# A change to a kernel

A Trainium2 kernel in raw Bass. Each change is traced through the code before it is run; then its result is given, and at the end why.

## The inputs

From the reference program:

~~~python
D_MODEL = 1024
BATCH = 1
SEQ = 512
DEPTH = 1
GRID_W = 64
CTX_LEN = 256
N_MIXERS = 4
EPS = 1e-6
N_MOD = 6
FNET_GROUPS = 4
FNET_GROUP_DIM = D_MODEL // FNET_GROUPS
NA_HEADS = 16
NA_HEAD_DIM = D_MODEL // NA_HEADS
NA_WIN_ROWS = 8
NA_WIN_COLS = 16
SG_CHUNK = 128
SG_GROUPS = 4
SG_DIM = D_MODEL
SG_GROUP_DIM = SG_DIM // SG_GROUPS
ATT_HEADS = 16
ATT_KV_HEADS = 4
ATT_GROUP = ATT_HEADS // ATT_KV_HEADS
ATT_HEAD_DIM = D_MODEL // ATT_HEADS
ATT_Q_BLOCK = 128
ROPE_THETA = 10000.0
FFN_DIM = 2816
FFN_CONV = 3
CONV_WIDTH = D_MODEL
CONV_K = 3
RET_HEADS = 4
RET_QK_DIM = D_MODEL // RET_HEADS
RET_V_DIM = 2 * RET_QK_DIM
RET_QK = RET_HEADS * RET_QK_DIM
RET_V = RET_HEADS * RET_V_DIM
CHUNK = 128
ROPE_BASE = 10000.0
D_FF = -(-8 * D_MODEL // (3 * 256)) * 256
IN_SIZES = (CONV_WIDTH, CONV_WIDTH, CONV_WIDTH, RET_QK, RET_QK, RET_V, RET_V, D_MODEL, D_MODEL)
N_IN = sum(IN_SIZES)
_drawn_inputs = setup_inputs
def setup_inputs(seed=0):
    out = dict(first_inputs(seed))
    for name, value in second_inputs(seed + 1).items():
        if name != "x":
            out[name + "_2"] = value
    return out
def setup_inputs(seed=0):
    import zlib
    import numpy as np
    out = dict(_drawn_inputs(seed))
    spreads = {}
    factors = {'b_mod': 3.503,
     'g_norm_mix': 8.0,
     'g_norm_ffn': 6.199,
     'b_ffn_conv': 21.598,
     'g_ret_2': 3.775}
    for name, (base, spread) in spreads.items():
        noise = np.random.default_rng([zlib.crc32(name.encode()), seed]).standard_normal(out[name].shape)
        drawn = base * np.exp(spread * noise) if base else spread * noise
        out[name] = jnp.asarray(drawn.astype(out[name].dtype))
    for name, factor in factors.items():
        out[name] = (out[name] * factor).astype(out[name].dtype)
    return out
~~~

## The kernel

This version passes the check below. Parts that the changes do not touch are left out, as marked.

~~~python
from contextlib import ExitStack
import numpy as np
import concourse.bass as bass
from concourse import mybir
P = 128
D = 1024
T = 512
KT = D // P
TT = T // P
FF = 2816
FT = FF // P
GROUP = 256
HEADS, QK, V = 4, 256, 512
QT, VT = QK // P, V // P
EPS = 1e-6
PANEL = 8 * P
RAW, SPLIT = 4, 2
# ... lines 18 to 20 left out
SHIFT_POOL = 4
# ... lines 22 to 25 left out
PAIR = 2
# ... lines 27 to 30 left out
REL = T + (TT - 1) * P
EIGHT = 6
SEVENS = FT - EIGHT
UP = 0
DN = [UP + PAIR * EIGHT, 0]
MIX = DN[0] + 2 * DOWN
EIGHT_GATES = 6
EIGHT_MIX = 6 + EIGHT_GATES
HEAD0 = MIX + EIGHT_MIX
KEPT = HEADS - 1
HEAD1 = HEAD0 + 2 * QT + KT
HEADP = 2 * QT + VT
HEAD3 = HEAD1 + (KEPT - 1) * HEADP
ROUT = HEAD3 + HEADP + VT
WO = ROUT + VT
DN[1] = WO + KT
SEVEN = [UP + PAIR * EIGHT, WO + KT, HEAD0]
START = [EIGHT, 0, 0, 0, 0]
STORES = KEPT * VT // PAIR
MIXES = (5 * KT - EIGHT_MIX) // PAIR + STORES
# ... lines 51 to 57 left out
HALF = T // 2
# ... lines 59 to 67 left out
XC, GB, GC, WQ, WK, WV, GSW, GA, GR = np.cumsum([0, D, D, D, D, D, 2 * D, 2 * D, D]).tolist()
# ... lines 69 to 79 left out
S_CONV, S_RET, S_MERGE, S_Q, S_K, S_V, S_S = 0, 0, 4, 8, 10, 12, 16
# ... lines 81 to 150 left out
def down_joined(f, j, what):
    at = {"u": 1, "w": 2, "v": 3, "x": 4, "c1": 6, "c2": 8}
# ... lines 153 to 155 left out
def v_at(base, order, u, what, half=1):
# ... lines 157 to 163 left out
def tables():
# ... lines 165 to 172 left out
    rope = np.stack([np.cos(ang), np.sin(ang)])
# ... lines 174 to 176 left out
def build(nc, t, out):
    F32, F32R = mybir.dt.float32, mybir.dt.float32r
    ALU, ACT = mybir.AluOpType, mybir.ActivationFunctionType
    MUL, ADD, SUB = ALU.mult, ALU.add, ALU.subtract
    ds = bass.ds
    ctx = ExitStack()
    with ctx:
        def sb(name, shape, dt=F32):
            return ctx.enter_context(nc.sbuf_tensor(name, shape, dt))
        def sem(name):
            return ctx.enter_context(nc.semaphore(name))
# ... lines 188 to 191 left out
        with nc.sbuf_tensor("wide_hi_plain", [P, FT, T], F32) as wide_hi_plain:
            pass
        wide_hi = sb("wide_hi", [P, FT, T], F32R)
        with nc.sbuf_tensor("wide_lo_plain", [P, FT, T], F32) as wide_lo_plain:
            pass
        wide_lo = sb("wide_lo", [P, FT, T], F32R)
        with nc.sbuf_tensor("gates_r", [P, 2 * KT, T], F32R) as gates_r:
            pass
        gates = sb("gates", [P, 2 * KT, T])
# ... lines 201 to 205 left out
        tmp = sb("tmp", [P, 7, T])
        with nc.sbuf_tensor("rope_r", [P, 2, T], F32R) as rope_r:
            pass
        rope = sb("rope", [P, 2, T])
        decay = sb("decay", [P, REL])
# ... lines 211 to 214 left out
        small = sb("small", [P, 8, TT])
# ... lines 216 to 218 left out
        ps = ctx.enter_context(nc.psum_tensor("ps", [P, 8, T], F32))
# ... lines 220 to 233 left out
        value_plain = wide_lo_plain[:, S_V:S_V + TT, :]
        value_scrap = wide_hi_plain[:, S_V:S_V + TT, :]
# ... lines 236 to 248 left out
        def f32(ap):
            return ap.bitcast(F32)
# ... lines 251 to 277 left out
        V_BANKS = {F1: (4, 5), F2: (4, 5), F7: (6, 7), F4: (6, 7), F5: (0, 1), F6: (2, 3), F3: (2, 3)}
        def v_banks(form):
            b0, b1 = V_BANKS[form]
# ... lines 281 to 327 left out
        def down_moving(form, p, k):
# ... lines 329 to 333 left out
            return wide_hi[:, row, t_], wide_lo[:, row, t_]
# ... lines 335 to 340 left out
        def sum6_psum(p):
            return ps[:, 0 if is_first(p) else 6, :]
# ... lines 343 to 348 stand in the diff
            return ps[:, (4, 2)[o], :]
        def value_psum(o):
            return ps[:, (5, 3)[o], :]
        def raw_pair(p):
            slot = unit_slot(p[0] - 3, unit_of(p)) if p[0] >= 3 else (SEVEN[p[0]] + PAIR * p[2]) % RAW
            return [raw[:, slot + s, :] for s in range(PAIR)]
        def raw_pair_loaded(engine, p, s):
# ... lines 356 to 359 left out
            slot = (SEVEN[f] + PAIR * o) % RAW + s
            if f == 0:
                engine.wait_ge(raw_loaded[slot], FNET_LOADS + 16 + 16 * e)
            else:
                engine.wait_ge(raw_loaded[slot], FNET_LOADS + LOADS[0 if f == 2 else 1] + 16 + 16 * (SEVEN[f] // RAW + e + o))
# ... lines 365 to 419 left out
        chain, act_chain = sem("chain"), sem("act_chain")
# ... lines 421 to 451 left out
        v_kept_loaded, V_KEPT = shift_summed, SHIFT_POOL
# ... lines 453 to 459 left out
            sem(n) for n in ("mix_done", "mix_step", "mix_free", "mix_hi_made", "mix_ready"))
        gate_done, gate_scaled, gate_free = sem("gate_done"), sem("gate_scaled"), sem("gate_free")
# ... lines 462 to 468 stand in the diff
            sem(n) for n in ("o_done", "o_squared", "o_added", "o_summed", "o_std", "o_rstd"))
        gsw_done, gsw_scaled, gsw_silu, o_gated, ret_made, ret_hi_made, ret_ready = (
            sem(n) for n in ("gsw_done", "gsw_scaled", "gsw_silu", "o_gated", "ret_made", "ret_hi_made", "ret_ready"))
# ... lines 472 to 478 left out
        def _(sp):
# ... lines 480 to 483 left out
            w_out_r = t["w_r_out_2"].rearrange("(h k p) n -> p h k n", h=HEADS, k=VT)
            def panel(p, slot, src, blocks):
                if isinstance(p, int) and HEAD0 <= p < HEAD0 + RAW:
                    pair_free(pair_of(2, MIXES - 2 + (p - HEAD0) // PAIR), (p - HEAD0) % PAIR)
# ... lines 488 to 566 left out
            def seven_panels(f):
                sources = [w_up[:, :, 0:FF], w_up[:, :, FF:2 * FF]] if f == 0 else [view(t[n], KT) for n in ("w_ff_gate_2", "w_ff_up_2")]
                def load(p):
                    slot = (SEVEN[f] + PAIR * p[2]) % RAW
                    for s, source in enumerate(sources):
                        if isinstance(p[1], int):
                            sp.wait_ge(split_done, SEVEN[f] + (number(p) - START[f]) * PAIR + s - RAW + 1)
# ... lines 574 to 582 left out
            def value_weights(u, block, second, half):
# ... lines 584 to 593 left out
                c0 = WV + (2 * u + second) * V
                sp.dma_start(v_raw(block, second, half), w_in[:, k0:k0 + 2, c0:c0 + V]).then_inc(v_loaded(block, second, half), 16)
            def value_store(u, what):
                side = what[0] == "b"
                sp.wait_ge(v_joined, v_join_at(u, what))
                c = int(what[1]) * 2
                sp.dma_start(kept_values[2 * u + side][:, c:c + 2, :], kept_stage[side]).then_inc(v_stored[side], 16)
# ... lines 601 to 618 left out
            def down_units(f, name):
                for u in range(UNITS):
                    n = STRASSEN_UNITS.index(u) if u in STRASSEN_UNITS else None
                    j, k0, blocks = STD_UNITS[u] if n is None else (1 + n // 2, n % 2 * KT, KT)
                    for s in range(PAIR):
                        last = u - 2
                        if u < 2:
                            pair_free(pair_of(f, FT - 2 + u), s)
                        elif last in STD_UNITS:
                            sp.wait_ge(split_done, std_panel(f, last, s) + 1)
# ... lines 629 to 634 left out
            with sp.Fori(1, EIGHT // 2) as i:
# ... lines 636 to 640 left out
            sp.dma_start(rope[:, :, :], t["rope"].rearrange("s p n -> p s n")).then_inc(rope_loaded, 16)
            def w_in_tile(off, j):
                return w_in[:, :, off + j * P:off + (j + 1) * P]
            def mix_panels():
                tiles = [(off, j) for j in range(2) for off in (XC, GC, GB)] + [(GA, g) for g in range(EIGHT_GATES)]
                for u, (off, j) in enumerate(tiles):
# ... lines 647 to 655 left out
                        value_weights(1, 0, second, half)
                for second in (1, 0):
                    for half in range(2):
# ... lines 659 to 671 stand in the diff
                        slot = (SEVEN[2] + PAIR * p[2]) % RAW + s
                        if n < 2:
                            half = (SEVEN[2] + n * PAIR + s) % RAW // 2
# ... lines 675 to 681 left out
            def rel_table(h):
                if not isinstance(h, int) or h:
                    sp.wait_ge(s_decayed, h * TT)
                sp.dma_start(decay[:, :], t["relative"]).then_inc(rel_loaded, 16)
            def head_projections(h, base, b0):
                for u in range(2 * QT):
                    src = w_in[:, :, ds(h * QK + (WQ, WK)[u // QT] + (u % QT) * P, P)]
                    panel(base + u, (b0 + u) % RAW, src, KT)
            def head_gate(h, base, b0):
                for u in range(VT):
                    panel(base + u, (b0 + u) % RAW, w_in[:, :, ds(h * V + GSW + u * P, P)], KT)
            def ret_out(h, base, b0):
                for u in range(VT):
                    if isinstance(h, int):
# ... lines 696 to 720 left out
            sp.wait_ge(s_decayed, HEADS * TT)
            sp.dma_start(identity_late, t["identity"]).then_inc(rel_loaded, 16)
            for i in range(2):
                t_ = slice(i * HALF, (i + 1) * HALF)
                for m0, m1 in OUT_STORES:
# ... lines 726 to 729 left out
                    sp.dma_start(out[m0 * P:m1 * P, t_].rearrange("(k p) n -> p k n", p=P), gates[:, m0:m1, t_]).then_inc(out_stored, 16)
            sp.wait_ge(out_stored, 16 * 2 * len(OUT_STORES))
        @block.gpsimd
        def _(pool):
# ... lines 734 to 749 left out
            nc.gpsimd.tensor_tensor(flat(wide_lo, S_DFTD), raw[:, 2, :], f32(flat(wide_hi, S_DFTD)), SUB).then_inc(dft_split, 1)
# ... lines 751 to 791 left out
            def add5(p):
                v = raw_pair(p)[1]
                raw_pair_loaded(pool, p, 1)
                if not opening(p):
                    last = earlier(p)
                    pool.wait_ge(form_hi_made, counted(HI, last, F5 if is_first(last) else "copy"))
                    if is_first(last):
                        pool.wait_ge(form_lo_pool, counted(LO_POOL, last, F5))
# ... lines 800 to 824 left out
            def pool_periods(f, pairs):
                with pool.Fori(START[f] // 2, pairs // 2 - 1) as i:
# ... lines 827 to 829 left out
                pool.wait_ge(product_done, counted(PRODUCTS, pair_of(f, pairs - 1), F6))
            def value_lo(u, form):
                for half in range(2):
# ... lines 833 to 838 stand in the diff
                loads = FNET_LOADS + (LOADS[0] if pair0[0] else 0)
                last_split(before - 2, loads)
                if pair0[0] == 2:
# ... lines 842 to 859 left out
            with pool.Fori(DN[0] // RAW, SEVEN[2] // RAW) as i:
                for u in range(RAW):
                    split_more(i * RAW + u, i, u, FNET_LOADS + LOADS[0])
            pool_first(pair_of(2, 0))
# ... lines 864 to 872 stand in the diff
            add7(pair0)
            last_split(SEVEN[1] - 1, FNET_LOADS + LOADS[1])
# ... lines 875 to 921 left out
            for i in range(2):
                t_ = slice(i * HALF, (i + 1) * HALF)
                for m in range(OUT_POOL, KT):
                    pool.wait_ge(out_gained[i], m - OUT_POOL + 1)
                    pool.wait_ge(norm_std[3], 2 * i + 2)
                    nc.gpsimd.tensor_tensor(gates[:, m, t_], gates[:, m, t_], tmp[:, 2, t_], MUL).then_inc(out_made_pool[i], 1)
        @block.tensor
        def _(pe):
# ... lines 930 to 996 left out
            for m in range(KT):
                g, e = m // 2, m % 2
                for k in range(2):
                    c0 = k * 2 * GROUP + e * P
# ... lines 1001 to 1057 left out
            def seven_up(f):
# ... lines 1059 to 1066 left out
                def bank_free(form, p):
# ... lines 1068 to 1072 left out
                    elif begins(p) and f == 2 and form in (F1, F6):
                        pe.wait_ge(v_joined, v_join_at(V_UNITS - 1, "w" if form == F1 else "b0"))
# ... lines 1075 to 1094 left out
                def mix_bank_free(form, n):
                    kind, j = MIX_PAIRS[n - 2] if n >= 2 else (None, None)
                    value = form == F7
                    if n < 2:
                        if n:
                            pe.wait_ge(v_joined, v_join_at(V_UNITS - 1, "a1"))
                        else:
                            pe.wait_ge(v_joined, v_join_at(V_UNITS - 1, "a0"))
# ... lines 1103 to 1157 left out
            def token_sums(i, slots):
                for s, squares, stop in slots:
                    pe.wait_ge(res_squared[3], squares)
                    for b in range(2):
                        c0 = i * HALF + b * P
# ... lines 1163 to 1291 left out
            def value_unit(u):
                for form in V_ORDER:
                    if form == F1:
                        if u:
                            pe.wait_ge(v_joined, v_join_at(u - 1, "a0"))
                        else:
                            pe.wait_ge(gate_free, EIGHT_GATES - 2)
                    elif form == F7:
                        if u:
                            pe.wait_ge(v_joined, v_join_at(u - 1, "b0"))
# ... lines 1302 to 1305 left out
                    elif form == F6:
                        if u:
                            pe.wait_ge(v_joined, v_join_at(u - 1, "a1"))
# ... lines 1309 to 1333 left out
            last = pair_of(2, MIXES - 1)
            pe.wait_ge(joined, joined_at(last, "u"))
# ... lines 1336 to 1341 left out
            def head_projections(h, base):
                first_head = isinstance(h, int) and h == 0
                for u in range(2 * QT):
# ... lines 1345 to 1349 left out
                    elif u == 0:
                        pe.wait_ge(mid_free, h * KT)
# ... lines 1352 to 1355 left out
                    tile(ps[:, u, :], base + u, u % 2, act_hi, act_lo).then_inc(qk_done, 1)
            def scores(h):
                pe.wait_ge(rot_ready, h * 2 * QT + 2 * QT)
# ... lines 1359 to 1364 left out
            def attend(h):
                pe.wait_ge(v_ready, h * TT + TT)
                pe.wait_ge(mid_free, h * KT + QUAD)
                for e in range(VT):
                    sl = slice(e * P, (e + 1) * P)
                    for k in range(TT):
                        if e == 0:
                            pe.wait_ge(s_ready, h * TT + k + 1)
# ... lines 1373 to 1375 left out
            def head_gate(h, base):
                pe.wait_ge(mid_free, h * KT + KT)
# ... lines 1378 to 1383 left out
            def ret_out(h, base, tiles, last=False):
                ret_hi, ret_lo = (w[:, S_RET:S_RET + VT, :] for w in (wide_hi, wide_lo))
                if last:
                    pe.wait_ge(gsw_scaled, VT - 1)
                    pe.wait_ge(o_std, HEADS)
                    for m, k in [(m, k) for ks in (range(VT - 1), [VT - 1]) for m in range(2) for k in ks]:
# ... lines 1390 to 1393 left out
                        pe.wait_ge(ret_ready, h * VT + k + 1)
                        ins = product(ps[:, m, :], *w_block((base + m // 2) % 2, 2 * k + m % 2), ret_hi[:, k, :], ret_lo[:, k, :],
                                      k == 0, k == VT - 1, opens=m == 0 and k == 0)
                        if k == VT - 1:
                            ins.then_inc(mid_done, 1)
                for m in tiles:
# ... lines 1400 to 1406 stand in the diff
                for m in tiles:
# ... lines 1408 to 1414 stand in the diff
            conv_out(range(4))
            scores(0)
            conv_out(range(4, KT))
            attend(0)
            def later_head(h, base):
                head_projections(h, base)
                ret_out(h - 1, base + 2 * QT, range(4))
                scores(h)
                ret_out(h - 1, base + 2 * QT, range(4, KT))
                attend(h)
            with pe.Fori(1, KEPT) as h:
                later_head(h, h * HEADP + (HEAD1 - HEADP))
            later_head(KEPT, HEAD3)
            head_gate(KEPT, HEAD3 + HEADP)
            ret_out(HEADS - 1, ROUT, range(2, KT), last=True)
            for m in range(KT):
                if m >= 4:
                    pe.wait_ge(act_ready[2], m - 3)
                tile(ps[:, 4 + m % 4, :], WO + m, m % 2, wide_hi[:, S_MERGE:S_MERGE + KT, :], wide_lo[:, S_MERGE:S_MERGE + KT, :],
# ... lines 1434 to 1438 left out
        def _(act):
            do = nc.scalar.activation
            def hi_of(dst, src, made, **how):
                do(dst, src, ACT.Identity, **how).then_inc(made, 1)
# ... lines 1443 to 1446 left out
            def x_squares(a):
# ... lines 1448 to 1450 left out
                do(tmp[:, 5:7, :].rearrange("p s t -> p (s t)"), x_tok[:, a, :], ACT.Square,
                   accum_out=small[:, 0, a:a + 1]).then_inc(act_chain, 1)
                act.wait_ge(act_chain, a + 1)
                do(small[:, 1, a:a + 1], small[:, 0, a:a + 1], ACT.Sqrt, scale=1.0 / D, bias=eps[:, :]).then_inc(x_std, 1)
# ... lines 1455 to 1462 left out
            do(rope_flat, silu_psum, ACT.Identity).then_inc(silu_row_copied, 1)
# ... lines 1464 to 1469 left out
            for m in range(2):
                act.wait_ge(u_done, m + 1)
                do(u_tile(m), u_bank(m), ACT.Identity).then_inc(u_copied, 1)
# ... lines 1473 to 1482 left out
            def shift_sum(m):
                act.wait_ge(shift_product, m + 1)
                do(mod_early[:, m, :], mod_early[:, m, :], ACT.Identity, scale=float(T), bias=early_cols("b_mod", m, 1),
                   accum_out=shift_dc[:, m:m + 1]).then_inc(shift_summed, 1)
# ... lines 1487 to 1500 left out
            for m in range(KT):
# ... lines 1502 to 1504 left out
                do(f_sine(m), f_odd(m)[:, 0:T // 2], ACT.Identity).then_inc(f_q_copied, 1)
# ... lines 1506 to 1510 left out
            do(dc_column(act_hi), dc_psum, ACT.Identity).then_inc(dc_step, 1)
# ... lines 1512 to 1532 left out
            def std(n, dst, bank, tokens=slice(0, T), count=1):
                act.wait_ge(norm_summed[n], count)
                do(dst[:, tokens], ps[:, bank, tokens], ACT.Sqrt, scale=1.0 / D, bias=eps[:, :]).then_inc(norm_std[n], 1)
            def token_copies(f, k):
# ... lines 1537 to 1540 left out
                do(ps[:, bank + 1, halves[1]], f32(act_hi[:, QUAD + k, halves[1]]), ACT.Identity).then_inc(gained, 1)
# ... lines 1542 to 1554 left out
            def form_hi_of(form, p):
# ... lines 1556 to 1569 left out
                elif form in (F1, F6):
                    act.wait_ge(panel_used, SEVEN[p[0]] - 1)
# ... lines 1572 to 1590 left out
            def sum_copy(p):
# ... lines 1592 to 1602 left out
                do(sum5_psum, sum5(p), ACT.Identity).then_inc(form_hi_made, 1)
            def half_copy(p):
                act.wait_ge(product_done, counted(PRODUCTS, p, F1))
                if begins(p) and p[0] == 2:
                    act.wait_ge(v_joined, v_join_at(V_UNITS - 1, "a1"))
# ... lines 1608 to 1611 left out
                do(part_q1, product_out(F1, p[2]), ACT.Identity).then_inc(half_copied, 1)
# ... lines 1613 to 1642 left out
            def conv_centre(j, bank):
                act.wait_ge(mix_step, j * 5 + 2)
                do(conv_tile(j), bank, ACT.Identity, scale=col("w_conv_2", j + KT)).then_inc(mix_step, 1)
            def conv_hi(j, bank):
                act.wait_ge(mix_free, j + 1)
                hi_of(wide_hi[:, j + S_CONV, :], bank, mix_hi_made)
            def gate_sigmoid(g, bank):
                act.wait_ge(gate_scaled, g + 1)
                do(gates[:, g, :], bank, ACT.Sigmoid).then_inc(gate_free, 1)
            def kept_copy(j, banks):
# ... lines 1653 to 1656 left out
                for s, bank in enumerate(banks):
                    act.wait_ge(kept_scaled, KT + PAIR * j + s + 1)
                    do(kept_stage[j % 2][:, s, :], bank, ACT.Identity).then_inc(kept_copied, 1)
# ... lines 1660 to 1662 left out
                act.dma_start(kept_gates[PAIR * j // VT][:, e:e + PAIR, :], kept_stage[j % 2]).then_inc(kept_stored[j % 2], 16)
            def kept_load(h):
                for i in range(2):
# ... lines 1666 to 1672 stand in the diff
                    return
                (kind, j), o = MIX_PAIRS[n], n % 2
                if n and MIX_PAIRS[n - 1][0] == "kept":
# ... lines 1676 to 1686 left out
            def act_periods(f):
                with act.Fori(START[f] // 2, FT // 2 - 1) as i:
                    for p in ((f, i, 1), (f, i + 1, 0)):
                        act_period(p)
                last = pair_of(f, FT - 1)
                act_period(last, make=False)
                seven_wide(last)
# ... lines 1694 to 1759 left out
            for sl, kept in silu_kept:
                do(kept, rope_flat[:, sl], ACT.Identity).then_inc(silu_row_copied, 1)
# ... lines 1762 to 1764 left out
            for sl, kept in silu_kept:
                do(silu_psum[:, sl], kept, ACT.Identity).then_inc(silu_row_copied, 1)
# ... lines 1767 to 1779 left out
            do(tmp[:, 4, :], ps[:, 3, :], ACT.Sqrt, scale=1.0 / D, bias=eps_squared[:, :]).then_inc(norm_std[1], 1)
# ... lines 1781 to 1805 left out
            def value_first(u):
# ... lines 1807 to 1809 left out
                do(kept_stage[0], v_banks(F1), ACT.Identity).then_inc(v_first_copied, 1)
# ... lines 1811 to 1834 left out
                act_period(pair_of(2, n))
            act_period(pair_of(2, MIXES - 1), make=False)
            mix_act(MIXES - 1)
# ... lines 1838 to 1865 stand in the diff
                    act.wait_ge(o_done, h * VT + e + 1)
                    if e >= 2:
# ... lines 1868 to 1877 left out
                def ret_hi(e):
                    act.wait_ge(ret_made, h * VT + e + 1)
                    hi_of(wide_hi[:, S_RET + e, :], ps[:, 4 + e, :], ret_hi_made)
                for e in range(VT if kept else 1):
                    gate(e)
# ... lines 1883 to 1888 stand in the diff
                gate(1)
                gate(2)
                ret_hi(0)
# ... lines 1892 to 1895 left out
            head(0)
            with act.Fori(1, KEPT) as h:
# ... lines 1898 to 1904 stand in the diff
                if m >= 2:
                    act.wait_ge(squares_added[2], m - 1)
# ... lines 1907 to 1909 left out
            for m in range(KT):
                act.wait_ge(wo_free, m + 1)
                do(gained_psum(m), res[:, m, :], ACT.Identity, scale=col("g_ffn_2", m)).then_inc(gained, 1)
                tokens = halves[0] if m < QUAD else slice(0, T)
                hi_of(act_hi[:, m, tokens], res[:, m, tokens], norm_hi_made[2], scale=col("g_ffn_2", m))
# ... lines 1915 to 1917 left out
                if m < QUAD:
                    hi_of(act_hi[:, m, halves[1]], t_sums[1][:, 0, :], t_hi_made)
                else:
                    hi_of(t_hi[1][:, m - QUAD, :, :], t_sums[1], t_hi_made)
# ... lines 1922 to 1942 left out
            def out_gain(m, i):
                do(gates[:, m, halves[i]], res[:, m, halves[i]], ACT.Identity, scale=col("g_final_2", m)).then_inc(out_gained[i], 1)
            def token_std(i):
                act.wait_ge(norm_summed[3], 3 * i + 1)
                do(small[:, 4, 2 * i:2 * i + 2], ps[:, QUAD:QUAD + 2, 0] if i else ps[:, 0, 0:2], ACT.Sqrt, scale=1.0 / D, bias=eps[:, :]).then_inc(norm_std[3], 1)
            def spread_copy(i):
                act.wait_ge(norm_summed[3], (3, 5)[i])
                do(tmp[:, 2, halves[i]], ps[:, i, HALF:T], ACT.Identity).then_inc(norm_std[3], 1)
# ... lines 1951 to 1954 left out
            def down_copies(f, k):
# ... lines 1956 to 1966 left out
                do(ps[:, bank + 1, halves[1]], f32(wide_hi[:, b, halves[1]]), ACT.Identity).then_inc(gained, 1)
# ... lines 1968 to 1975 left out
            def down_half_copy(f, j):
                act.wait_ge(product_done, counted(PRODUCTS, (3 + f, j - 1, 1), F7))
                act.wait_ge(joined, joined_at(pair_of(f, FT - 1), "c1") if j == 1 else down_joined(f, j - 1, "c1"))
                do(part_q1, ps[:, 1, halves[0]], ACT.Identity).then_inc(half_copied, 2)
# ... lines 1980 to 2070 left out
        def _(dve):
            tt, ts, stt = nc.vector.tensor_tensor, nc.vector.tensor_scalar, nc.vector.scalar_tensor_tensor
            links = [0]
            def link(ins):
                links[0] += 1
                ins.then_inc(chain, 1)
                dve.wait_ge(chain, links[0])
            def lo_of(dst, src, hi, made, ready, n):
                dve.wait_ge(made, n)
                tt(dst, src, f32(hi), SUB).then_inc(ready, 1)
            def x_rstds(a):
                dve.wait_ge(x_std, a + 1)
                nc.vector.reciprocal(small[:, 2, a:a + 1], small[:, 1, a:a + 1]).then_inc(x_rstd, 1)
# ... lines 2084 to 2262 left out
            def seven_taps(p):
# ... lines 2264 to 2266 left out
                stt(out=c[:, 1:T], in0=g[:, 0:T - 1], scalar=col("w_ffn_conv", j), in1=c[:, 1:T], op0=MUL, op1=ADD).then_inc(conv_step[0], 1)
# ... lines 2268 to 2318 left out
            def conv_start(j, xc, gc, done, more):
                x = tmp[:, 0, :]
                dve.wait_ge(*done)
# ... lines 2322 to 2325 left out
            def conv_taps(j, gc):
                c = conv_tile(j)
                dve.wait_ge(mix_step, j * 5 + 3)
                stt(out=c[:, 1:T], in0=gc[:, 0:T - 1], scalar=col("w_conv_2", j), in1=c[:, 1:T], op0=MUL, op1=ADD).then_inc(mix_step, 1)
# ... lines 2330 to 2332 left out
            def conv_value(j, gb, done):
                dve.wait_ge(*done)
# ... lines 2335 to 2339 left out
            def gate_scale(g, bank, done):
                dve.wait_ge(*done)
                tt(bank, bank, tmp[:, 4, :], MUL).then_inc(gate_scaled, 1)
            def kept_scale(bank, done):
                dve.wait_ge(*done)
                tt(bank, bank, tmp[:, 4, :], MUL).then_inc(kept_scaled, 1)
            def mix_early(n):
                (kind, j), p = MIX_PAIRS[n], pair_of(2, n)
                c1, c2 = gate_psum(p[2]), value_psum(p[2])
                done, more = (joined, joined_at(p, "c1")), (joined, joined_at(p, "c2"))
# ... lines 2350 to 2397 left out
            def ffn_product():
                def eight_conv(j):
# ... lines 2400 to 2405 left out
                    stt(out=c[:, 1:T], in0=g[:, 0:T - 1], scalar=w[0], in1=c[:, 1:T], op0=MUL, op1=ADD).then_inc(conv_step[0], 1)
                    dve.wait_ge(conv_step[0], j * 3 + 2)
                    stt(out=c[:, 0:T - 1], in0=g[:, 1:T], scalar=w[2], in1=c[:, 0:T - 1], op0=MUL, op1=ADD).then_inc(conv_step[0], 1)
# ... lines 2409 to 2449 left out
                last = pair_of(0, FT - 1)
# ... lines 2451 to 2541 left out
            def value_join(u, what):
# ... lines 2543 to 2561 left out
                else:
                    dve.wait_ge(v_joined, v_join_at(u, "v"))
                    if what == "b0" or u:
                        dve.wait_ge(v_stored[1], V_STORED[1] + 16 * (2 * u + (what == "b0")))
# ... lines 2566 to 2585 left out
            dve.wait_ge(v_joined, v_join_at(V_UNITS - 1, "b0"))
# ... lines 2587 to 2590 left out
            value_join(V_UNITS - 1, "a1")
# ... lines 2592 to 2602 left out
            last = pair_of(2, MIXES - 1)
            dve_period(last, make=False)
            join("c2", last)
            mix_early(MIXES - 1)
            dve.wait_ge(norm_std[1], 2)
            link(nc.vector.reciprocal(tmp[:, 6, :], tmp[:, 6, :]))
# ... lines 2609 to 2655 stand in the diff
                        dve.wait_ge(mid_done, m + 1)
                        link(tt(mid_psum(m), mid_psum(m), scale, MUL))
                        tt(gates[:, m, :], mid_psum(m), gates[:, m, :], MUL).then_inc(mid_free, 1)
# ... lines 2659 to 2667 left out
                def gated(e):
                    dve.wait_ge(gsw_silu, h * VT + e + 1)
                    stt(out=ps[:, 4 + e, :], in0=ps[:, 4 + e, :], scalar=col("g_ret_2", h * VT + e), in1=tmp[:, e, :],
                        op0=MUL, op1=MUL).then_inc(o_gated, 1)
                def scaled(e):
# ... lines 2673 to 2680 stand in the diff
                    dve.wait_ge(o_std, h + 1)
# ... lines 2682 to 2690 stand in the diff
                nc.vector.reciprocal(tmp[:, 6, :], tmp[:, 6, :]).then_inc(o_rstd, 1)
                gated(0)
                gsw(1)
                gated(1)
                scaled(0)
                scaled(1)
# ... lines 2697 to 2723 stand in the diff
                    merged_lo(KT - 1)
            dve.wait_ge(rope_loaded, 16)
            dve.wait_ge(mix_ready, KT)
            dve.wait_ge(gate_free, 2 * KT)
            key_scale = small[:, 3, :]
            dve.wait_ge(keys_done, 1)
            ts(key_scale, ps[:, 7, 0:TT], QK ** -0.5 / P, None, MUL).then_inc(key_scale_made, 1)
            for s in range(2):
                ins = tt(rope[:, s, :], rope[:, s, :], scale, MUL)
            link(ins)
            head(0)
            with dve.Fori(1, KEPT) as h:
                head(h)
            head(KEPT)
            merge(HEADS - 1, last=True)
            def late_sums(m):
# ... lines 2740 to 2743 left out
                if m < QUAD:
                    stt(out=sums[:, 0, :], in0=res[:, m, halves[1]], scalar=col("g_ffn_2", m), in1=gained_psum(m)[:, halves[0]],
# ... lines 2746 to 2797 left out
            last = pair_of(1, FT - 1)
# ... lines 2799 to 2809 left out
            def down_t_sums(f, k):
# ... lines 2811 to 2817 left out
                tt(t4, t4, f32(wide_lo[:, b, halves[0]]), ADD).then_inc(t_summed, 1)
# ... lines 2819 to 2954 left out
            def token_rstd(i):
                dve.wait_ge(norm_std[3], 2 * i + 1)
                rstd_col = small[:, 5, 2 * i:2 * i + 2]
                nc.vector.reciprocal(rstd_col, small[:, 4, 2 * i:2 * i + 2]).then_inc(norm_rstd[3], 1)
# ... lines 2959 to 2966 left out
            dve.wait_ge(rel_loaded, 16 * HEADS + 16)
# ... lines 2968 to 3003 left out
~~~

## The check

Each version is built for the chip and then run in the instruction-level simulator with its race detector on. The run must end, and the outputs must be finite and agree with the reference within bounds. A version can fail by a data race, a semaphore race, a deadlock, NaN or inf, wrong values, a read of memory that it has not written, or a refusal by the build. The simulator fills memory that was never written with NaN and refuses most reads of bytes that still belong to an earlier tile. The race detector takes semaphore waits and drains, with what follows from them, as order. Queue order serves between TensorE's matmuls and transposes, except in the row-tile case below; on another engine it does not order a compute instruction's write after an earlier compute instruction's read, whatever the distance. It also counts as data races, when nothing orders them, two engines on one PSUM bank and 32-partition quadrant, reads included; two matmuls from different row tiles of one tiling mode into one bank and quadrant; and two Pool instructions in which different Q7 cores both read or both write the same 16 partitions, the cores being counted from each operand's start partition. A wait on an engine's compute instruction covers its earlier compute instructions. Most reads of SBUF or PSUM bytes last written under another tensor's name are refused, padding included.

## Change 1, to the kernel above

~~~diff
--- before.py
+++ after.py
@@ -343,6 +343,8 @@
         def gained_psum(m):
             return ps[:, 4 + m % 4, :]
         square_psum = ps[:, 1, :]
+        def rotated(r, i):
+            return ps[:, QT * r + 1 - i, :]
         def mid_psum(m):
             return ps[:, (m + QUAD) % KT, :]
         def gate_psum(o):
@@ -462,7 +464,7 @@
         decay_args, decay_made = sem("decay_args"), sem("decay_made")
         qk_done, rot_step, rot_made, rot_hi_made, rot_ready = (
             sem(n) for n in ("qk_done", "rot_step", "rot_made", "rot_hi_made", "rot_ready"))
-        v_done, v_summed, v_mean, v_hi_made, v_ready = (sem(n) for n in ("v_done", "v_summed", "v_mean", "v_hi_made", "v_ready"))
+        v_centred, v_summed, v_mean, v_hi_made, v_ready = (sem(n) for n in ("v_centred", "v_summed", "v_mean", "v_hi_made", "v_ready"))
         s_done, s_decayed, s_hi_made, s_ready = (sem(n) for n in ("s_done", "s_decayed", "s_hi_made", "s_ready"))
         mid_done, mid_free, mid_added = sem("mid_done"), sem("mid_free"), sem("mid_added")
         o_done, o_squared, o_added, o_summed, o_std, o_rstd = (
@@ -659,13 +661,11 @@
                         value_weights(1, 1, second, half)
                 for what in ("b1", "a0", "b0", "a1", ):
                     value_store(0, what)
-                value_store(1, "b1")
-                value_store(1, "a0")
                 for n, (kind, j) in enumerate(MIX_PAIRS):
                     p = pair_of(2, n)
                     if n == 2:
-                        value_store(1, "b0")
-                        value_store(1, "a1")
+                        for what in ("b1", "a0", "b0", "a1"):
+                            value_store(1, what)
                     pair_tiles = {"first": [(XC, j), (GC, j)], "second": [(XC, j + 1), (GC, j + 1)], "value": [(GB, j), (GB, j + 1)],
                                   "gate": [(GA, j), (GA, j + 1)], "kept": [(GSW, PAIR * j), (GSW, PAIR * j + 1)]}[kind]
                     for s, (off, i) in enumerate(pair_tiles):
@@ -833,6 +833,11 @@
                     pool.wait_ge(v_form_hi, v_at(V_HI, V_ORDER, u, form, half))
                     nc.gpsimd.tensor_tensor(two(v_lo(u, form, half)), v_source(u, form, half), two(f32(v_hi(u, form, half))), SUB
                                             ).then_inc(v_form_lo_pool, 1)
+            def value_centred_lo(h):
+                for a in range(TT):
+                    pool.wait_ge(v_hi_made, h * TT + a + 1)
+                    nc.gpsimd.tensor_tensor(wide_lo[:, S_V + a, :], value_plain[:, a, :], f32(wide_hi[:, S_V + a, :]), SUB
+                                            ).then_inc(v_ready, 1)
             def pool_first(pair0):
                 pair1 = later(pair0)
                 before = SEVEN[pair0[0]]
@@ -864,9 +869,22 @@
             pool_periods(2, MIXES)
             for p in range(HEAD0, HEAD0 + 2):
                 split_more(p, p // RAW, p % RAW, FNET_LOADS + LOADS[1])
-            with pool.Fori((HEAD0 + 2) // RAW, SEVEN[1] // RAW) as i:
+            def four_splits(i):
                 for u in range(RAW):
                     split_more(i * RAW + u, i, u, FNET_LOADS + LOADS[1])
+            four_splits((HEAD0 + 2) // RAW)
+            value_centred_lo(0)
+            with pool.Fori((HEAD0 + 2) // RAW + 1, (HEAD1 + 2) // RAW) as i:
+                four_splits(i)
+            with pool.Fori(1, KEPT) as h:
+                i = h * (HEADP // RAW) + (HEAD1 + 2 - HEADP) // RAW
+                four_splits(i)
+                value_centred_lo(h)
+                four_splits(i + 1)
+            four_splits((HEAD3 + 2) // RAW)
+            value_centred_lo(KEPT)
+            with pool.Fori((HEAD3 + 2) // RAW + 1, SEVEN[1] // RAW) as i:
+                four_splits(i)
             pair0, pair1 = pair_of(1, 0), pair_of(1, 1)
             last_split(SEVEN[1] - 2, FNET_LOADS + LOADS[1])
             add5(pair0)
@@ -1400,7 +1418,7 @@
                     if m >= 4 and last:
                         pe.wait_ge(merge_ready, m - 3)
                     elif m >= 4:
-                        pe.wait_ge(s_decayed, h * TT + TT + m - 3)
+                        pe.wait_ge(s_ready, h * TT + TT + m - 3)
                     tile(ps[:, m % 4, :] if last else mid_psum(m), base + m // 2, (m // 2) % 2, ret_hi, ret_lo, (ret_ready, h * VT) if m == 0 else None,
                          k=VT, part=m % 2, parts=2).then_inc(mid_done, 1)
             def conv_out(tiles):
@@ -1408,7 +1426,7 @@
                     if m == 0:
                         pe.wait_ge(key_scale_made, 1)
                     if m >= 4:
-                        pe.wait_ge(s_decayed, m - 3)
+                        pe.wait_ge(s_ready, m - 3)
                     tile(mid_psum(m), HEAD0 + 2 * QT + m, m % 2, wide_hi[:, S_CONV:S_CONV + KT, :],
                          wide_lo[:, S_CONV:S_CONV + KT, :], (mix_ready, 0) if m == 0 else None).then_inc(mid_done, 1)
             head_projections(0, HEAD0)
@@ -1666,7 +1684,7 @@
                     act.wait_ge(kept_stored[i], LOADED + 16 * (STORES // 2))
                 act.wait_ge(s_ready, h * TT + TT)
                 if not isinstance(h, int):
-                    act.wait_ge(mid_added, h * KT)
+                    act.wait_ge(rot_ready, h * 2 * QT + 2 * QT)
                 act.dma_start(tmp[:, 0:VT, :], kept_gates[ds(h, 1)].rearrange("h p e t -> p (h e) t")).then_inc(kept_loaded, 16)
             def mix_act(n):
                 if n < 0:
@@ -1838,28 +1856,37 @@
             def value_load(h):
                 src = kept_values[h:h + 1] if isinstance(h, int) else kept_values[ds(h, 1)]
                 act.dma_start(value_plain, src.rearrange("h p a n -> p (h a) n")).then_inc(v_kept_loaded, 16)
+            def value_sums(h):
+                act.wait_ge(v_kept_loaded, V_KEPT + h * 16 + 16)
+                for a in range(TT):
+                    do(value_scrap[:, a, :], value_plain[:, a, :], ACT.Identity, accum_out=small[:, 6, a:a + 1]).then_inc(v_summed, 1)
+                act.wait_ge(v_summed, h * TT + TT)
             for i in range(2):
                 act.wait_ge(v_stored[i], V_STORED[i] + 16 * 2 * V_UNITS)
             act.wait_ge(product_done, counted(PRODUCTS, pair_of(2, MIXES - 1), F4))
             value_load(0)
             def head(h):
                 kept = not isinstance(h, int) or h < KEPT
-                act.wait_ge(v_kept_loaded, V_KEPT + h * 16 + 16)
-                for a in range(TT):
-                    do(value_scrap[:, a, :], value_plain[:, a, :], ACT.Identity, accum_out=small[:, 6, a:a + 1]).then_inc(v_summed, 1)
-                act.wait_ge(v_summed, h * TT + TT)
+                if isinstance(h, int) and h == 0:
+                    value_sums(0)
                 do(small[:, 7, :], small[:, 6, :], ACT.Identity, scale=-1.0 / V).then_inc(v_mean, 1)
                 act.wait_ge(v_mean, h + 1)
                 for a in range(TT):
-                    hi_of(wide_hi[:, S_V + a, :], value_plain[:, a, :], v_hi_made, bias=small[:, 7, a:a + 1])
+                    do(value_plain[:, a, :], value_plain[:, a, :], ACT.Identity, bias=small[:, 7, a:a + 1]).then_inc(v_centred, 1)
+                def rotated_hi(r):
+                    for i in range(QT):
+                        act.wait_ge(rot_made, h * 2 * QT + QT * r + i + 1)
+                        hi_of(wide_hi[:, S_Q + QT * r + i, :], rotated(r, i), rot_hi_made)
+                rotated_hi(0)
+                for a in range(TT):
+                    act.wait_ge(v_centred, h * TT + a + 1)
+                    hi_of(wide_hi[:, S_V + a, :], value_plain[:, a, :], v_hi_made)
+                rotated_hi(1)
                 act.wait_ge(decay_args, h + 1)
                 do(decay[:, :], decay[:, :], ACT.Exp).then_inc(decay_made, 1)
-                for u in range(2 * QT):
-                    act.wait_ge(rot_made, h * 2 * QT + u + 1)
-                    hi_of(wide_hi[:, S_Q + u, :], tmp[:, 2 + u % 2, :], rot_hi_made)
                 for a in range(TT):
                     act.wait_ge(s_decayed, h * TT + a + 1)
-                    hi_of(wide_hi[:, S_S + a, :], tmp[:, a % 2, :], s_hi_made)
+                    hi_of(wide_hi[:, S_S + a, :], ps[:, a, :], s_hi_made)
                 if kept:
                     kept_load(h)
                 for e in range(VT):
@@ -1883,6 +1910,7 @@
                 act.wait_ge(o_summed, h + 1)
                 do(tmp[:, 6, :], ps[:, 2, :], ACT.Sqrt, scale=1.0 / V, bias=eps[:, :]).then_inc(o_std, 1)
                 if kept:
+                    value_sums(h + 1)
                     for e in range(VT):
                         ret_hi(e)
                     return
@@ -1898,7 +1926,7 @@
                 head(h)
             head(KEPT)
             for m in range(KT):
-                act.wait_ge(mid_added, (HEADS - 1) * KT + m + 1)
+                act.wait_ge(mid_added, m + 1)
                 hi_of(wide_hi[:, S_MERGE + m, :], ps[:, m % 4, :], merge_hi_made)
             load_sqrt()
             def res_square(m):
@@ -2609,47 +2637,52 @@
             for k in range(KT):
                 stt(out=res[:, k, :], in0=res[:, k, :], scalar=col("g_final", k), in1=tmp[:, 6, :], op0=MUL, op1=MUL
                     ).then_inc(res_scaled, 1)
+            def ret_lo(h, e):
+                lo_of(wide_lo[:, S_RET + e, :], ps[:, 4 + e, :], wide_hi[:, S_RET + e, :], ret_hi_made, ret_ready, h * VT + e + 1)
             def head(h):
                 kept, first_head = not isinstance(h, int) or h < KEPT, isinstance(h, int) and h == 0
                 if not first_head:
-                    dve.wait_ge(ret_ready, h * VT)
+                    dve.wait_ge(ret_made, h * VT)
+                def rotate(r):
+                    a, b = ps[:, QT * r, :], ps[:, QT * r + 1, :]
+                    n = h * 10 + 4 * r
+                    dve.wait_ge(qk_done, h * 2 * QT + QT * (r + 1))
+                    if r:
+                        dve.wait_ge(rot_made, h * 2 * QT + QT * r)
+                    tt(tmp[:, 0, :], a, rope[:, 0, :], MUL).then_inc(rot_step, 1)
+                    tt(tmp[:, 1, :], b, rope[:, 1, :], MUL).then_inc(rot_step, 1)
+                    tt(tmp[:, 2, :], b, rope[:, 0, :], MUL).then_inc(rot_step, 1)
+                    tt(a, a, rope[:, 1, :], MUL).then_inc(rot_step, 1)
+                    dve.wait_ge(rot_step, n + 3)
+                    tt(rotated(r, 0), tmp[:, 0, :], tmp[:, 1, :], SUB).then_inc(rot_made, 1)
+                    dve.wait_ge(rot_step, n + 4)
+                    tt(rotated(r, 1), a, tmp[:, 2, :], ADD).then_inc(rot_made, 1)
+                def rotated_lo(r):
+                    for i in range(QT):
+                        lo_of(wide_lo[:, S_Q + QT * r + i, :], rotated(r, i), wide_hi[:, S_Q + QT * r + i, :],
+                              rot_hi_made, rot_ready, h * 2 * QT + QT * r + i + 1)
+                rotate(0)
+                if not first_head:
+                    for e in range(VT):
+                        ret_lo(h - 1, e)
+                rotated_lo(0)
+                rotate(1)
                 dve.wait_ge(rel_loaded, h * 16 + 16)
                 ts(tmp_wide, decay[:, :], 0.0, lg[:, ds(h, 1)], ALU.max, MUL).then_inc(rot_step, 1)
-                dve.wait_ge(rot_step, h * 10 + 1)
+                rotated_lo(1)
+                dve.wait_ge(rot_step, h * 10 + 9)
                 ts(decay[:, :], decay[:, :], 0.0, lg[:, ds(h + HEADS, 1)], ALU.min, MUL).then_inc(rot_step, 1)
-                dve.wait_ge(rot_step, h * 10 + 2)
+                dve.wait_ge(rot_step, h * 10 + 10)
                 tt(decay[:, :], decay[:, :], tmp_wide, ADD).then_inc(decay_args, 1)
-                for r in range(2):
-                    a, b = ps[:, QT * r, :], ps[:, QT * r + 1, :]
-                    n = h * 10 + 2 + 4 * r
-                    dve.wait_ge(qk_done, h * 2 * QT + QT * (r + 1))
-                    if r or not first_head:
-                        dve.wait_ge(rot_ready, h * 2 * QT + QT * r)
-                    for i, (x0, x1, op) in enumerate(((0, 1, SUB), (1, 0, ADD))):
-                        if i:
-                            dve.wait_ge(rot_made, h * 2 * QT + QT * r + i)
-                        tt(tmp[:, 0, :], a, rope[:, x0, :], MUL).then_inc(rot_step, 1)
-                        tt(tmp[:, 1, :], b, rope[:, x1, :], MUL).then_inc(rot_step, 1)
-                        dve.wait_ge(rot_step, n + 2 * i + 2)
-                        tt(tmp[:, 2 + i, :], tmp[:, 0, :], tmp[:, 1, :], op).then_inc(rot_made, 1)
-                    for i in range(QT):
-                        lo_of(wide_lo[:, S_Q + QT * r + i, :], tmp[:, 2 + i, :], wide_hi[:, S_Q + QT * r + i, :],
-                              rot_hi_made, rot_ready, h * 2 * QT + QT * r + i + 1)
-                for a in range(TT):
-                    dve.wait_ge(v_hi_made, h * TT + a + 1)
-                    stt(out=wide_lo[:, S_V + a, :], in0=value_plain[:, a, :], scalar=small[:, 7, a:a + 1],
-                        in1=f32(wide_hi[:, S_V + a, :]), op0=ADD, op1=SUB).then_inc(v_ready, 1)
                 dve.wait_ge(decay_made, h + 1)
                 for a in range(TT + 1):
                     if a < TT:
                         dve.wait_ge(s_done, h * TT + a + 1)
-                        if a >= 2:
-                            dve.wait_ge(s_ready, h * TT + a - 1)
                         c0 = (TT - 1 - a) * P
-                        stt(out=tmp[:, a % 2, :], in0=ps[:, a, :], scalar=key_scale[:, a:a + 1], in1=decay[:, c0:c0 + T],
+                        stt(out=ps[:, a, :], in0=ps[:, a, :], scalar=key_scale[:, a:a + 1], in1=decay[:, c0:c0 + T],
                             op0=MUL, op1=MUL).then_inc(s_decayed, 1)
                     if a:
-                        lo_of(wide_lo[:, S_S + a - 1, :], tmp[:, (a - 1) % 2, :], wide_hi[:, S_S + a - 1, :],
+                        lo_of(wide_lo[:, S_S + a - 1, :], ps[:, a - 1, :], wide_hi[:, S_S + a - 1, :],
                               s_hi_made, s_ready, h * TT + a)
                 if first_head:
                     for m in range(KT):
@@ -2673,8 +2706,6 @@
                     dve.wait_ge(o_rstd, h + 1)
                     dve.wait_ge(o_gated, h * VT + e + 1)
                     tt(ps[:, 4 + e, :], ps[:, 4 + e, :], tmp[:, 6, :], MUL).then_inc(ret_made, 1)
-                def ret_lo(e):
-                    lo_of(wide_lo[:, S_RET + e, :], ps[:, 4 + e, :], wide_hi[:, S_RET + e, :], ret_hi_made, ret_ready, h * VT + e + 1)
                 if kept:
                     for e in range(VT):
                         gated(e)
@@ -2682,9 +2713,6 @@
                     nc.vector.reciprocal(tmp[:, 6, :], tmp[:, 6, :]).then_inc(o_rstd, 1)
                     for e in range(VT):
                         scaled(e)
-                        if e:
-                            ret_lo(e - 1)
-                    ret_lo(VT - 1)
                     return
                 gsw(0)
                 dve.wait_ge(o_std, h + 1)
@@ -2697,27 +2725,26 @@
                 gsw(2)
                 gated(2)
                 scaled(2)
-                ret_lo(0)
-                ret_lo(1)
-                ret_lo(2)
+                ret_lo(h, 0)
+                ret_lo(h, 1)
+                ret_lo(h, 2)
                 gsw(3)
                 gated(3)
                 scaled(3)
-                ret_lo(3)
+                ret_lo(h, 3)
             def merged_lo(m):
                 lo_of(wide_lo[:, S_MERGE + m, :], ps[:, m % 4, :], wide_hi[:, S_MERGE + m, :], merge_hi_made, merge_ready, m + 1)
             def merge(h, last=False):
                 dve.wait_ge(ret_ready, h * VT + VT)
                 dve.wait_ge(s_ready, h * TT + (TT if last else 2 * TT))
                 for m in range(KT):
-                    if m >= 2:
-                        dve.wait_ge(mid_added, h * KT + m - 1)
                     dve.wait_ge(mid_done, (h + 1) * KT + m + 1)
                     mid = ps[:, m % 4, :] if last else mid_psum(m)
-                    scaled_, merged = (mid, mid) if last else (tmp[:, m % 2, :], gates[:, m, :])
-                    tt(scaled_, mid, gates[:, KT + m, :], MUL).then_inc(mid_free, 1)
-                    dve.wait_ge(mid_free, (h + 1) * KT + m + 1)
-                    tt(merged, gates[:, m, :], scaled_, ADD).then_inc(mid_added, 1)
+                    link(tt(mid, mid, gates[:, KT + m, :], MUL))
+                    if last:
+                        tt(mid, gates[:, m, :], mid, ADD).then_inc(mid_added, 1)
+                    else:
+                        tt(gates[:, m, :], gates[:, m, :], mid, ADD).then_inc(mid_free, 1)
                     if last and m:
                         merged_lo(m - 1)
                 if last:
~~~

### Trace

1. The hunks, in order.
- `rotated(r, i)` names bank `2r + 1 - i`: banks 1, 0 for r = 0 and 3, 2 for r = 1.
- `v_done` becomes `v_centred`.
- SP: `value_store(1, "b1")` and `"a0"` move to `n == 2`.
- Pool gains `value_centred_lo`, incrementing `v_ready`; the split loop is cut around it.
- PE: the `m >= 4` waits move from `s_decayed` to `s_ready`.
- `kept_load` waits on `rot_ready` in place of `mid_added`.
- ACT: `value_sums` moves one head early; `value_plain` is centred in place; hi parts come from PSUM; Exp moves later.
- ACT's final wait on `mid_added` becomes `m + 1`.
- DVE: rotation and decayed scores go into banks 0 to 3; `ret_lo` moves into the next head; `merge` works in place and uses `link`.

2. Pool indices. The old loop covered every i from `(HEAD0 + 2) // RAW` to `SEVEN[1] // RAW`. With `HEADP` = 8 and B = `(HEAD1 + 2) // RAW`: `HEAD1 = HEAD0 + 12`, so A = B - 3. Splits run A, then A+1 and A+2, h = 1 gives B, B+1, h = 2 gives B+2, B+3, and `HEAD3 = HEAD1 + 16` gives B+4. Each i appears once. Pool's operands are all SBUF, which is legal.

3. Can Pool block PE? `value_centred_lo(h)` waits on `v_hi_made`, which ACT raises after `rotated_hi(0)`, needing `qk_done` at 4h + 2. `UP` = 0, `DN[0]` = 12, and `DOWN` is left out. Since `HEAD0` and `HEAD0 + 1` are split apart and the loop starts at `(HEAD0 + 2) // RAW`, `HEAD0 + 2` starts group A. Group A holds `HEAD0 + 2` to `+ 5`, so all four projection panels are split before Pool blocks. For h = 1, panels `HEAD1`, `HEAD1 + 1` lie in group B-1, and group B precedes the block. DVE's `rotate(0)` then has its panels, and the chain resolves.

4. Rotation on DVE, h = 0, r = 0. Four products raise `rot_step` to 1..4. `rotated(0, 0)` writes bank 1 after `rot_step >= 3`, which covers both reads of `b`. `rotated(0, 1)` writes bank 0 after `>= 4`. `tt(a, a, ...)` writes bank 0 in place after the first product read `a`, with only two products between and no wait. Is that covered? The check says queue order on an engine other than TensorE does not order a write after an earlier read, whatever the distance. The lines are:
`tt(tmp[:, 0, :], a, rope[:, 0, :], MUL)` reads `ps[:, 0, :]`; `tt(a, a, rope[:, 1, :], MUL)` writes `ps[:, 0, :]`. No `dve.wait_ge` stands between them; the first wait, `rot_step >= n + 3`, comes after the fourth product. Nothing orders this write after that read. It occurs in the first `rotate(0)` of head 0, on every schedule: a data race.

5. Counts of `rot_step`. r = 1 uses n = 4: waits 7 and 8. The `tmp_wide` product gives 9, the in-place `ts` waits 9 and gives 10, ten per head as before. `rotate(1)` waits `rot_made >= 2` before rewriting `tmp[:, 0:3]`, which closes that reuse.

6. `tmp_wide`. Its definition is left out. The `ts` that writes it follows `rotate(1)` with only `rel_loaded` in between, while the two final rotation instructions read `tmp[:, 0:3]`. With `REL` = 896 it spans two rows of `tmp`; whether those are rows 0 to 2 cannot be told from the printed lines.

7. ACT against DVE on the rotated banks. ACT reads bank 1 after `rot_made >= 1`, while DVE may still be on bank 0: different banks, and DVE's reads of bank 1 ended at `rot_step` 3. `rotated_lo` waits `rot_hi_made` per tile, so DVE reads bank 1 after ACT finished it while ACT is on bank 0. PE's `scores` waits `rot_ready >= 4h + 4` before rewriting banks 0 to 3. These pairs are ordered.

8. Scores. The `stt` writes bank a in place with one PSUM input. ACT reads it after `s_decayed`, `lo_of` after `s_hi_made`. `mid_psum(4)` is bank `(4 + QUAD) % 8`, bank 0 for `QUAD` = 4, and PE now waits `s_ready >= m - 3`, the last reader of that bank. The moved wait covers the longer life of the bank.

9. Deferred `ret_lo(h - 1, e)`. It reads banks 4 to 7 after `ret_hi_made`; PE's `ret_out` tile m = 0 carries `(ret_ready, h * VT)` into `tile`, whose body is left out. PE's order is projections, then `ret_out`, and DVE's is `rotate(0)`, then `ret_lo`, so no cycle arises. At the head's start `ret_made >= h * VT` covers `gated`'s reads of `tmp[:, e]`.

10. `link` inside `merge`. `links[0]` is a Python counter, fixed when the body is traced. Non-last `merge` appears to be called from `head` in the lines left out at 2659 to 2667, and `head(h)` runs in `dve.Fori(1, KEPT)`, two trips. On trip h = 2 `chain` already exceeds the traced values by 8, so `dve.wait_ge(chain, links[0])` passes at once and the add can read `mid` unordered; all later links are short by 8 as well. The call site is not printed, so this is noted as likely, and it comes after step 4 in any case.

11. ACT values. The centring writes `value_plain` after `v_summed` (waited inside `value_sums`) and `v_mean`; `hi_of` waits `v_centred`. The write to `small[:, 7]` for head h + 1 follows waits on later ACT instructions. `value_sums(h + 1)` writes `value_scrap` after `o_summed`, which follows `attend`'s reads through PE order; it needs `value_load(h + 1)`, whose position is left out. The scrap write under `wide_hi_plain` precedes the `hi_of` rewrite under `wide_hi`, ordered by `v_summed`.

12. Remaining counts. `mid_added` now rises only in the last merge, 1 to 8, matching `m + 1`. `mid_free` still rises 8 per merge. `kept_load` waits `s_ready`, which follows DVE's rotation and `tmp_wide` reads, and `merge` no longer uses `tmp`. The later `value_store(1, ...)` could hold `value_join`, which waits `v_stored[1]` for `b0` at `16 * (2 + 1)`, the store of unit 1's `b1`. PE's `mix_bank_free` waits on joins `a0` and `a1` of the last unit, and DVE waits join `b0`. SP reaches `n == 2` only after loading pairs 0 and 1, whose waits at lines 675 to 681 are left out; a cycle through them cannot be confirmed from the printed lines.

13. Weighing. The write of `ps[:, 0, :]` by `tt(a, a, ...)` after an unwaited read on DVE is certain on every schedule and is met in head 0's first rotation. The stale `link` values come later. A deadlock from the moved stores would come earlier but rests on unprinted lines. The forecast is a data race.

Verdict before the run: it fails with a data race (chance of passing: 6 in 100).

### Result

The version failed with a data race.

~~~text
RaceCondition: Single-core race (core 0)
READ(ps) without proper synchronization with prior op WRITE(ps) which is DVE instruction #1008, but this READ is only synchronized with DVE instructions through #1007.
Prior Instruction I-13407 : DVE TensorTensor wait:S[mid_done]>=R[DVE_tmp_13404] out=[dt.float32@ps_set+2048:[[4096, 128], [1, 512]]] in=[dt.float32@ps_set+2048:[[4096, 128], [1, 512]], dt.float32@gates_set+4096:[[8192, 128], [1, 512]]] op=AluOpType.mult  update:S[chain]++1
Current Instruction I-13409 : DVE TensorTensor wait:S[chain]>=72 out=[dt.float32@gates_set:[[8192, 128], [1, 512]]] in=[dt.float32@gates_set:[[8192, 128], [1, 512]], dt.float32@ps_set+2048:[[4096, 128], [1, 512]]] op=AluOpType.add  update:S[mid_free]++1
~~~

## Trying a fix

Step 10 found this. The message's bank 4 and rows 0 and 8 of `gates` are m = 0 of a non-last `merge`; I-13407 waits on a register, while I-13409 keeps the fixed `chain` 72. A repair can use a head-based count, which `mid_added` can supply.

~~~diff
--- before.py
+++ after.py
@@ -1927,5 +1927,5 @@
             head(KEPT)
             for m in range(KT):
-                act.wait_ge(mid_added, m + 1)
+                act.wait_ge(mid_added, (HEADS - 1) * KT + m + 1)
                 hi_of(wide_hi[:, S_MERGE + m, :], ps[:, m % 4, :], merge_hi_made)
             load_sqrt()
@@ -2741,8 +2741,11 @@
                     dve.wait_ge(mid_done, (h + 1) * KT + m + 1)
                     mid = ps[:, m % 4, :] if last else mid_psum(m)
-                    link(tt(mid, mid, gates[:, KT + m, :], MUL))
+                    scaled_mid = tt(mid, mid, gates[:, KT + m, :], MUL)
                     if last:
+                        link(scaled_mid)
                         tt(mid, gates[:, m, :], mid, ADD).then_inc(mid_added, 1)
                     else:
+                        scaled_mid.then_inc(mid_added, 1)
+                        dve.wait_ge(mid_added, h * KT + m + 1)
                         tt(gates[:, m, :], gates[:, m, :], mid, ADD).then_inc(mid_free, 1)
                     if last and m:
~~~

Three non-last merges raise `mid_added` to 24 by their products, each add waiting for its own product. The last merge takes it to 32 by its adds, which ACT's wait now matches. Its `link` stands outside the loop, so `chain` stays exact. The bank is still released by `mid_free` after the add. The unwaited overwrite in `rotate` from step 4 was not the reported pair but could still be refused, as could something in the last head. Chance of passing: 66 in 100.

The patched version passed the check.

The run confirms that the patched version builds and passes the check, with no second fault behind the first; on a chip it was not run. The patch cures the fault: each non-last add now waits for its own multiply, and of the change only ACT's count on `mid_added` goes back to its former value. The totals 24 and 32, and "so `chain` stays exact", rest on left-out calls of `merge` and `link`. Neither hunk was run alone.

## Why change 1 failed

The rule comes from the code: `link` waits on `links[0]`, a Python integer fixed at tracing, while `dve.Fori(1, KEPT)` runs its body twice. A wait met on the first trip is therefore already met on the second. Before the change, `merge` waited on `mid_free` at `(h + 1) * KT + m + 1`, which follows `h`.

The Trainium skill, "VectorE: DVE Perf Modes", reports stale reads on trn2 between consecutive DVE instructions without a semaphore, so a chip is at risk; this pair on a chip is not run.

The trace in hindsight. The outcome was reached by a wrong cause. Step 4 decided it, calling `tt(a, a, rope[:, 1, :], MUL)` "a data race"; step 13 called it "certain on every schedule" and ranked it first. Both are false for this check: the run went through head 0 without that report, and the patched version passes with those lines unchanged. Why the check accepts that write cannot be told from the printed lines, and its wording on writes after reads suggests otherwise; on a chip it is not run.

Step 10 held the real cause, but rested on the left-out call of `merge`. Steps 6, 9, 11 and 12 also rested on left-out lines; the patched version settles them for the simulator, with no deadlock. Step 12 said that `mid_free` "still rises 8 per merge", which is false for the last merge: in the failing version, as in the patched one, its multiplies and adds raise only `chain` and `mid_added`. No printed wait asks `mid_free` for more than 32.

To carry over. When a change calls a helper that counts semaphore values in a Python variable, check whether the call is traced inside a `Fori` body. There, on a semaphore that is never lowered, a wait for an increment that every trip makes needs a value that grows with the trips, such as an expression of the loop index, so compute it for the second trip. Waits after the loop must also count the increments of every trip.
